# A change to a kernel

A Trainium2 kernel in raw Bass. Each change is traced through the code before it is run; then its result is given, and at the end why.

## The inputs

From the reference program:

~~~python
D_MODEL = 2048
BATCH = 1
SEQ = 256
DEPTH = 2
N_MIXERS = 2
POOL_WINDOWS = (2, 4, 8, 16)
N_POOL_GROUPS = len(POOL_WINDOWS)
POOL_GROUP = D_MODEL // N_POOL_GROUPS
RET_HEADS = 8
RET_QK_DIM = D_MODEL
RET_V_DIM = 2 * D_MODEL
RET_HEAD_QK = RET_QK_DIM // RET_HEADS
RET_HEAD_V = RET_V_DIM // RET_HEADS
RET_CHUNK = 128
ROPE_BASE = 10000.0
D_FF = 4 * D_MODEL
N_POOL_LAYERS = (DEPTH + 1) // 2
N_RET_LAYERS = DEPTH // 2
EPS = 1e-6
ADA_SCALE = 0.5
kernel_name = 'hybrid_pool_retention_adaln_trunk'
_drawn_inputs = setup_inputs
def setup_inputs(seed: int = 0) -> dict:
    key = jax.random.key(seed)
    ks = jax.random.split(key, 13)
    D = D_MODEL
    nrm = jax.random.normal
    x = nrm(ks[0], (BATCH, SEQ, D), jnp.float32)
    c = nrm(ks[1], (BATCH, D), jnp.float32)
    ada_w = nrm(ks[2], (DEPTH, 2, D, 3 * D), jnp.float32) * (ADA_SCALE * D ** -0.5)
    ada_b = nrm(ks[3], (DEPTH, 2, 3 * D), jnp.float32) * 0.02
    norm_g = 1.0 + 0.05 * nrm(ks[4], (DEPTH, 2, D), jnp.float32)
    pool_w = nrm(ks[5], (N_POOL_LAYERS, N_POOL_GROUPS, POOL_GROUP, POOL_GROUP), jnp.float32) * POOL_GROUP ** -0.5
    pool_scale = 1.0 + 0.1 * nrm(ks[6], (N_POOL_LAYERS, D), jnp.float32)
    ret_w_in = nrm(ks[7], (N_RET_LAYERS, D, 2 * RET_QK_DIM + 2 * RET_V_DIM), jnp.float32) * D ** -0.5
    ret_w_out = nrm(ks[8], (N_RET_LAYERS, RET_V_DIM, D), jnp.float32) * RET_V_DIM ** -0.5
    mlp_w1 = nrm(ks[9], (DEPTH, D, D_FF), jnp.float32) * D ** -0.5
    mlp_w2 = nrm(ks[10], (DEPTH, D_FF, D), jnp.float32) * D_FF ** -0.5
    final_g = 1.0 + 0.05 * nrm(ks[11], (D,), jnp.float32)
    return {'x': x, 'c': c, 'ada_w': ada_w, 'ada_b': ada_b, 'norm_g': norm_g,
            'pool_w': pool_w, 'pool_scale': pool_scale, 'ret_w_in': ret_w_in, 'ret_w_out': ret_w_out,
            'mlp_w1': mlp_w1, 'mlp_w2': mlp_w2, 'final_g': final_g}
def setup_inputs(seed=0):
    import zlib
    import numpy as np
    out = dict(_drawn_inputs(seed))
    spreads = {}
    factors = {}
    for name, (base, spread) in spreads.items():
        noise = np.random.default_rng([zlib.crc32(name.encode()), seed]).standard_normal(out[name].shape)
        drawn = base * np.exp(spread * noise) if base else spread * noise
        out[name] = __import__('jax').numpy.asarray(drawn.astype(out[name].dtype))
    for name, factor in factors.items():
        out[name] = (out[name] * factor).astype(out[name].dtype)
    return out
~~~

## The kernel

This version passes the check below. Parts that the changes do not touch are left out, as marked.

~~~python
from contextlib import ExitStack
import numpy as np
import concourse.bass as bass
from concourse import mybir
ALU = mybir.AluOpType
ACT = mybir.ActivationFunctionType
AX_X = mybir.AxisListType.X
F32 = mybir.dt.float32
F32R = mybir.dt.float32r
P = 128
D = 2048
S = 256
TT = S // P
KT = D // P
FF = 4 * D
NB = 512
CH = 8
CK = KT // CH
RING = 4
LEAD = RING
AW = 1024
SEG = KT * D // AW
HEADS = 8
GROUP_HEADS = 4
# ... lines 25 to 29 left out
UNIT = {
    "m1": dict(U=1, E=1, SQ=1),
    "m2": dict(U=1, E=1, XA=1),
    "q": dict(U=1, E=1, RO=1),
    "k": dict(U=1, E=1, RO=1),
    "g": dict(U=1, E=1),
# ... lines 36 to 42 stand in the diff
    def add(self, **more):
        for k, v in more.items():
            self.n[k] += v
    def unit(self, kind):
        self.add(**UNIT[kind])
    def of(self, k):
        per = self.per.get(k, 0)
        return self.n[k] if self.reg is None or per == 0 else self.reg * per + self.n[k]
    def enter(self, reg, per):
        self.reg, self.per, self.kept = reg, per, dict(self.n)
    def leave(self, trips):
        for k in self.NAMES:
            seen = self.n[k] - self.kept[k]
            assert seen <= self.per.get(k, 0), (k, seen, self.per)
            self.n[k] = self.kept[k] + trips * self.per.get(k, 0)
        self.reg, self.per = None, {}
# ... lines 59 to 65 stand in the diff
M_ROUND = dict(U=8, E=8, SQ=4, XA=4, TB=8, TL=8, SB=3)
R_ROUND = dict(U=16, E=20, XA=4, RO=4, TB=16, TL=8, SC=4, Y=4, AD=SEG, SG=1, CS=1, SB=3)
def mlp_round(plan):
    spread, what = plan
    return dict(M_ROUND, AD=sum(spread), SG=1 if what else 0, CS=1 if what == "col" else 0)
MLP_PLAN = {
# ... lines 72 to 83 left out
DVE_STEPS = {3: {1: [("probs", 0)]}, 4: {3: [("norm", 0)]}, 5: {1: [("probs", 1)], 3: [("lo", 0)]},
# ... lines 85 to 87 left out
def program(nc, x_in, c_in, ada_w, ada_b, norm_g, pool_w, pool_scale, ret_w_in, ret_w_out, mlp_w1, mlp_w2,
            final_g, ident_in, cos_in, sin_in, decay_in, rcount_in, out):
    with ExitStack() as ctx:
        def sb(name, shape, dt=F32):
            return ctx.enter_context(nc.sbuf_tensor(name, shape, dt))
        def sem(name):
            return ctx.enter_context(nc.semaphore(name))
        raw = sb("raw", [P, RING, CK, NB])
        w_hi = sb("w_hi", [P, RING, CK, NB], F32R)
# ... lines 97 to 102 stand in the diff
        a_hi = sb("a_hi", [P, KT, S], F32R)
        a_lo = sb("a_lo", [P, KT, S], F32R)
        gate = sb("gate", [P, D])
        ev = sb("ev", [P, 2, TT, NB])
        ident = sb("ident", [P, P])
        ones = sb("ones", [P, P])
        diag = sb("diag", [P, TT, P])
# ... lines 110 to 112 left out
        mod_col = sb("mod_col", [P, 8, KT])
        gain_col = sb("gain_col", [P, 4, KT])
        cond = sb("cond", [P, KT])
# ... lines 116 to 121 left out
        minus_half = sb("minus_half", [P, TT])
        y_stats = sb("y_stats", [P, TT, 6])
        y_mv = sb("y_mv", [P, TT, 2])
        y_var = sb("y_var", [P, TT])
        y_rstd = sb("y_rstd", [P, TT])
        scratch = sb("scratch", [P, 8192 + 384])
        h32 = scratch[:, 0:4096].rearrange("p (k t) -> p k t", k=KT)
        win = [scratch[:, 4096 + 1024 * i:5120 + 1024 * i].rearrange("p (k t) -> p k t", k=4) for i in range(2)]
        layer_scale = scratch[:, 6144:8192]
        hbuf = [scratch[:, 512 * i:512 * (i + 1)].rearrange("p (k t) -> p k t", k=2) for i in range(2)]
# ... lines 132 to 142 left out
        acc = [[ctx.enter_context(nc.psum_tensor(f"acc{p}{t}", [P, NB], F32)) for t in range(TT)] for p in range(2)]
        tb = [ctx.enter_context(nc.psum_tensor(f"tb{i}", [P, NB], F32)) for i in range(2)]
        mod_ps = ctx.enter_context(nc.psum_tensor("mod_ps", [P, NB], F32))
        score_ps = ctx.enter_context(nc.psum_tensor("score_ps", [P, NB], F32))
        raw_in = [sem(f"raw_in{i}") for i in range(RING)]
        ada_in = [sem(f"ada_in{i}") for i in range(RING)]
# ... lines 149 to 157 left out
        ones_set = sem("ones_set")
# ... lines 159 to 167 left out
        tr_done = sem("tr_bank_filled")
        tevac = sem("tr_bank_evacuated")
        tlo = sem("tr_bank_split")
# ... lines 171 to 179 left out
        var_done = sem("y_var_done")
        z_rstd = sem("y_rstd_done")
# ... lines 182 to 188 stand in the diff
        gate_ready = sem("gate_ready")
        gate_part = sem("gate_part")
        gain_ready = sem("gain_ready")
# ... lines 192 to 196 left out
        hhi_done = sem("h_hi_done")
        h_ready = sem("h_ready")
# ... lines 199 to 208 left out
        def _(sp):
            n = Count()
            ada_flat = ada_w.rearrange("i s d (j k) -> (i s) d j k", j=3)
            def load_chunk(c, source):
# ... lines 213 to 226 stand in the diff
                    step = next(s for s in range(CH) if count * (s + 1) // CH > j)
                    behind[min(CH - 1, step + 2)].append(a0 + j)
                for c in range(CH):
# ... lines 230 to 239 left out
            sp.wait_ge(rows_zero, 1)
            sp.dma_start(rows[0:KT, 2, :], c_in.rearrange("b (k p) -> (b k) p", p=P)).then_inc(rows_in, 16)
            sp.dma_start(rows[0:64, 1, :], norm_g.rearrange("i s (k p) -> (i s k) p", p=P)).then_inc(rows_in, 16)
            bias_rows = ada_b.rearrange("i s (j p) -> (i s) j p", p=P)
            for i in range(4):
                sp.dma_start(rows[2 * KT * i:2 * KT * (i + 1), 0, :], bias_rows[i, 0:2 * KT, :]).then_inc(rows_in, 16)
# ... lines 246 to 269 stand in the diff
                    spread, what = plan
                    kept_seg = {(0, 0): 5, (0, 3): 8, (1, 0): 11}.get((layer, first))
                    def group(g, seg):
                        for u in range(M_UNITS):
                            if u < 4:
                                source = rows_of(mlp_w1[layer], bass.ds(g * (4 * NB) + u * NB, NB))
                            else:
                                source = group_rows_of(mlp_w2[layer], g, u - 4)
                            unit(M_KINDS[u], source, seg, sum(spread[:u]), spread[u])
                    if trips == 1:
                        group(first, kept_seg)
                    else:
                        with sp.Fori(0, trips) as r:
                            n.enter(r, mlp_round(plan))
                            group(r + first, (2, r))
                        n.leave(trips)
            def retention():
                with sp.Fori(0, 2) as r:
                    n.enter(r, R_ROUND)
                    for i, kind in enumerate(R_KINDS):
# ... lines 290 to 292 left out
                        else:
                            if kind in "qk":
                                col = r * (2 * NB) + (D * (kind == "k") + pair * NB)
                            else:
                                col = r * (GROUP_HEADS * NB) + (2 * D + 2 * D * (kind == "g") +
# ... lines 298 to 309 left out
        def _(pe):
            n = Count()
            def chunk(c, lhs_hi, lhs_lo, pair, first, last):
                for j in range(CK):
                    for t in range(TT):
                        tok = slice(t * P, (t + 1) * P)
                        for i, (l, w) in enumerate(((lhs_lo, w_hi), (lhs_hi, w_lo), (lhs_hi, w_hi))):
                            mm = nc.tensor.matmul(acc[pair][t][:], l[:, CK * c + j, tok], w[:, c % RING, j, :],
# ... lines 318 to 330 left out
            def transposes(source, split):
                for b in range(2):
                    pe.wait_ge(tevac, n.of("TB") + (b - 1))
                    pe.wait_ge(tlo, n.of("TL"))
                    for j in range(2):
                        for t in range(TT):
                            m = 2 * b + j
                            tr = nc.tensor.transpose(tb[b][:, j * S + t * P:j * S + (t + 1) * P],
                                                     source(t)[:, m * P:(m + 1) * P], ident[:])
                    tr.then_inc(tr_done, 1)
                n.add(TB=2, TL=2 if split else 0)
            def mod_bank_free():
                if n.n["CS"]:
# ... lines 344 to 377 stand in the diff
            for i in range(3):
                tr = nc.tensor.transpose(tb[0][:, i * P:(i + 1) * P], rows[:, i, :], ident[:])
            tr.then_inc(setup_T, 1)
# ... lines 381 to 393 stand in the diff
                        pe.wait_ge(p_lo, gi + 1)
                        if gi >= 2:
# ... lines 396 to 416 stand in the diff
                                    transposes(lambda t: ev[:, pair, t, :], True)
                                hooks[2] = [transpose_squares]
                            if u < 4:
                                unit("m1", u % 2, hooks, (h_hi, h_lo), ready_h)
                            else:
# ... lines 422 to 428 stand in the diff
                        group()
                    else:
                        with pe.Fori(0, trips) as r:
                            n.enter(r, mlp_round(plan))
                            group()
                        n.leave(trips)
            def scores(hd):
                pe.wait_ge(tevac, n.of("TB"))
                if hd:
                    pe.wait_ge(prob_done, n.of("SC"))
                w = (hd % 2) * 2
                for part, q0 in ((0, 0), (1, P)):
                    for j in range(2):
                        mm = nc.tensor.matmul(score_ps[:, part * S:part * S + S - q0],
# ... lines 443 to 446 left out
            def weigh(pair):
                pe.wait_ge(prob_done, n.of("Y") + 1)
                pe.wait_ge(evac, n.of("E") * TT)
# ... lines 450 to 454 left out
            def transpose_rotated():
                pe.wait_ge(rot_done, n.of("RO") * TT)
                transposes(lambda t: rot[:, t, :], False)
            def transpose_z():
                pe.wait_ge(z_done, n.of("Y"))
                transposes(lambda t: ybuf[:, t, :], True)
# ... lines 461 to 467 stand in the diff
                    split0 = n.of("TL")
                    for i, kind in enumerate(R_KINDS):
                        hooks = {}
# ... lines 471 to 474 left out
                        if kind == "m2":
                            unit(kind, i % 2, hooks, (a_hi, a_lo), lambda c: pe.wait_ge(tlo, split0 + (c + 1)))
# ... lines 477 to 485 left out
        def _(act):
            n = Count()
            def hi(c, ahead=0):
                u = n.of("U") + ahead
                if c % 1 == 0:
                    act.wait_ge(raw_in[c % RING], (u * 2 + (c // RING + 1)) * 16)
                if not (n.reg is None and u * CH + c < RING):
                    act.wait_ge(w_used, u * CH + (c - RING + 1))
                nc.scalar.activation(w_hi[:, c % RING], raw[:, c % RING], ACT.Copy).then_inc(hi_ready, 1)
# ... lines 495 to 503 left out
            def evacuate(pair, func, target, counts=True):
                for t in range(TT):
                    nc.scalar.activation(target[:, t, :], acc[pair][t][:], func).then_inc(evac, 1)
                n.add(E=1)
            def evacuate_T(targets, b):
                act.wait_ge(tr_done, n.of("TB") + 1)
                nc.scalar.activation(targets, tb[b][:].rearrange("p (k t) -> p k t", k=2), ACT.Copy).then_inc(tevac, 1)
                n.add(TB=1)
            def squares(block_):
                for t in range(TT):
                    if n.reg is not None or n.of("SB"):
                        act.wait_ge(ssq_done, (n.of("SB") - 1) * TT + t + 1)
                    nc.scalar.activation(sq_junk[:, t, :], x[:, t, block_ * NB:(block_ + 1) * NB], ACT.Square,
                                         accum_out=ssq[:, t, block_:block_ + 1]).then_inc(ssq_done, 1)
# ... lines 518 to 544 stand in the diff
            load_gate_bias(0)
            act.dma_start(layer_scale, pool_scale.to_broadcast([P, D])).then_inc(scale_in, 16)
            act.wait_ge(rows_in, 16 * 6)
            nc.scalar.activation(rows[:, 2, :], rows[:, 2, :], ACT.Silu).then_inc(cond_rows, 1)
# ... lines 549 to 581 stand in the diff
                                        k = 4 * (u - 1) + 2 * b
                                        evacuate_T(a_hi[:, k:k + 2, :], b)
                                hooks[2] = [upper]
                            if u > 4:
                                def block_squares(u=u):
                                    act.wait_ge(x_added, n.of("XA") * TT)
                                    squares(u - 5)
                                hooks[2] = [block_squares]
                            ending[0] = end and u == M_UNITS - 1
                            steps(hooks)
                            unit_done()
                            if u < 4:
                                if u < 2:
                                    act.wait_ge(x_added, (n.of("XA") - (1 - u)) * TT)
                                evacuate(u % 2, ACT.Relu, ev[:, u % 2])
                                for t in range(TT):
                                    act.wait_ge(evac, (n.of("E") - 1) * TT + t + 1)
                                    nc.scalar.activation(ev[:, u % 2, t, :], ev[:, u % 2, t, :],
                                                         ACT.Square).then_inc(sq_done, 1)
                            else:
                                if u >= 6:
                                    act.wait_ge(x_added, (n.of("XA") - 1) * TT)
                                evacuate(u % 2, ACT.Copy, ev[:, u % 2])
                            n.unit(M_KINDS[u])
                            n.add(E=-1)
                    if trips == 1:
                        group(layer == 1 and first == 3)
                    else:
                        with act.Fori(0, trips) as r:
                            n.enter(r, mlp_round(plan))
                            group(False)
                        n.leave(trips)
            def between():
                act.wait_ge(x_added, n.of("XA") * TT)
                squares(3)
            def retention():
# ... lines 618 to 624 stand in the diff
                        hooks = {s: [lambda what=w, i=i: step(what, i) for w in ws]
                                 for s, ws in ACT_STEPS.get(i, {}).items()}
                        if i > 12:
                            def block_squares(i=i):
                                act.wait_ge(x_added, n.of("XA") * TT)
# ... lines 630 to 633 left out
                        if i < 2:
                            act.wait_ge(x_added, (n.of("XA") - (1 - i)) * TT)
                        elif i in (2, 8):
                            act.wait_ge(rot_done, (n.of("RO") - 1) * TT)
# ... lines 638 to 647 left out
            def step(what, i):
                if what[0] in ("q", "k"):
                    target = qT if what[0] == "q" else kT
# ... lines 651 to 676 left out
            for t in range(TT):
                nc.scalar.activation(x[:, t, :], x[:, t, :], ACT.Copy, scale=rstd[:, t:t + 1]).then_inc(xn_done, 1)
        @block.vector
        def _(dve):
            n = Count()
            def lo(c, ahead=0):
# ... lines 683 to 700 stand in the diff
                done = 0
                for s in range(CH):
                    if s < CH - LEAD:
                        lo(s + LEAD)
# ... lines 705 to 711 left out
            def columns(index):
                dve.wait_ge(col_mm, n.of("CS") + 1)
# ... lines 714 to 737 left out
            def mean_square():
# ... lines 739 to 743 left out
                nc.vector.tensor_scalar(meansq[:], ssum[:], 1.0 / D, EPS, ALU.mult, ALU.add).then_inc(ms_done, 1)
# ... lines 745 to 750 left out
            def gains():
                m = n.n["NO"]
                dve.wait_ge(col_used, 2 * (m + 1))
                nc.vector.scalar_tensor_tensor(out=gain_col[:, m, :], in0=mod_col[:, 2 * m + 1, :], scalar=1.0,
# ... lines 755 to 805 stand in the diff
            for gi, w in enumerate(WINDOWS):
                h = h32[:, 4 * gi:4 * gi + 4, :]
                cur, at, s = h, 0, 1
                at = 0
                while s < w:
# ... lines 811 to 815 left out
                    cur, at, s = dst, 1 - at, 2 * s
# ... lines 817 to 819 left out
                pool_op(nc.vector.scalar_tensor_tensor(out=p, in0=cur, scalar=1.0 / w, in1=h, op0=ALU.mult,
                                                       op1=ALU.subtract))
                own()
                pool_op(nc.vector.tensor_tensor(p[:, :, :w], cur[:, :, :w], rcount[:, :, :w], ALU.mult), 1)
                own()
# ... lines 825 to 837 stand in the diff
                dve.wait_ge(gate_ready, b + 1)
# ... lines 839 to 872 stand in the diff
                                        lower_T(4 * (u - 1) + 2 * b, b)
                                hooks[2] = [lower]
                            steps(hooks, sum(spread[:u]), spread[u], end and u == M_UNITS - 1)
                            if u >= 4:
                                if what == "now":
                                    gate_block(u - 4)
                                    dve.wait_ge(gate_ready, n.of("GB"))
                                add_block(u % 2, u - 4)
                            n.unit(M_KINDS[u])
                        n.add(SB=3)
                        if what == "col":
                            columns(bass.ds(r + 4, 1))
                    if trips == 1:
                        group(0, layer == 1 and first == 3)
                    else:
                        with dve.Fori(0, trips) as r:
                            n.enter(r, mlp_round(plan))
                            group(r, False)
                        n.leave(trips)
            def rotate(p, i):
                for t in range(TT):
                    src = ev[:, p, t, :].rearrange("p (h i) -> p h i", h=2)
# ... lines 895 to 909 left out
            def step(what, r):
                name, hd = what
# ... lines 912 to 918 left out
                elif name == "norm":
# ... lines 920 to 922 left out
                    for t in range(TT):
                        dve.wait_ge(ret_in, 48)
                        dve.wait_ge(bn_done, n.of("Y") * TT + (t + 1))
                        nc.vector.bn_aggr(y_mv[:, t, :], y_stats[:, t, :]).then_inc(mv_done, 1)
                    dve.wait_ge(mv_done, (n.of("Y") + 1) * TT)
                    nc.vector.tensor_scalar(y_var[:], y_mv[:, :, 1], EPS, None, ALU.add).then_inc(var_done, 1)
                    for t in range(TT):
                        nc.vector.scalar_tensor_tensor(out=ybuf[:, t, :], in0=ybuf[:, t, :], scalar=y_mv[:, t, 0:1],
                                                       in1=ev[:, 0, t, :], op0=ALU.subtract,
                                                       op1=ALU.mult).then_inc(z_mul, 1)
                    n.add(E=1, Y=1)
                else:
                    for b in range(2):
# ... lines 936 to 942 stand in the diff
                dve.wait_ge(ret_in, 48)
                with dve.Fori(0, 2) as r:
                    n.enter(r, R_ROUND)
                    for i, kind in enumerate(R_KINDS):
                        hooks = {s: [lambda w=w: step(w, r) for w in ws] for s, ws in DVE_STEPS.get(i, {}).items()}
# ... lines 948 to 970 left out
            for t in range(TT):
                dve.wait_ge(xn_done, t + 1)
                nc.vector.tensor_tensor(x[:, t, :], x[:, t, :], final_gain, ALU.mult).then_inc(o_ready, 1)
# ... lines 974 to 1027 stand in the diff
    ident = np.eye(P, dtype=np.float32)
    inv = np.float32(10000.0) ** (-np.arange(0, 2 * P, 2, dtype=np.float32) / np.float32(2 * P))
    ang = (np.arange(S, dtype=np.float32)[:, None] * inv[None, :]).astype(np.float64)
# ... lines 1031 to 1058 left out
~~~

## The check

Each version is built for the chip and then run in the instruction-level simulator with its race detector on. The run must end, and the outputs must be finite and agree with the reference within bounds. A version can fail by a data race, a semaphore race, a deadlock, NaN or inf, wrong values, a read of memory that it has not written, or a refusal by the build. The simulator fills memory that was never written with NaN and refuses most reads of bytes that still belong to an earlier tile.

## Change 1, to the kernel above

~~~diff
--- before.py
+++ after.py
@@ -36,7 +36,7 @@
     "v": dict(U=1, E=1),
 }
 class Count:
-    NAMES = ("U", "E", "SQ", "XA", "RO", "TB", "TL", "SC", "Y", "AD", "SG", "CS", "GB", "NO", "HT", "SB")
+    NAMES = ("U", "E", "SQ", "XA", "RO", "TB", "TL", "SC", "Y", "AD", "AP", "SH", "SG", "CS", "GB", "NO", "HT", "SB")
     def __init__(self):
         self.n = {k: 0 for k in self.NAMES}
         self.reg, self.per = None, {}
@@ -59,7 +59,7 @@
 M_KINDS = ["m1"] * 4 + ["m2"] * 4
 PAIR = ["q", "k", "g", "v", "g", "v"]
 R_KINDS = PAIR * 2 + ["m2"] * 4
-ADA_GATE_NOW = ([8, 6, 6, 6, 6, 0, 0, 0], "now")
+ADA_GATE_NOW = ([5, 5, 5, 5, 4, 4, 4, 0], "now")
 ADA_COL = ([4] * 8, "col")
 ADA_GATE_KEPT = ([5, 5, 5, 5, 4, 4, 4, 0], "kept")
 ADA_NONE = ([0] * 8, None)
@@ -97,6 +97,7 @@
         w_lo = sb("w_lo", [P, RING, CK, NB], F32R)
         ada_raw = sb("ada_raw", [P, RING, AW])
         ada_acc = sb("ada_acc", [P, D])
+        ada_row = sb("ada_row", [P, 2, NB])
         x = sb("x", [P, TT, D])
         h_hi = sb("h_hi", [P, KT, S], F32R)
         h_lo = sb("h_lo", [P, KT, S], F32R)
@@ -182,7 +183,9 @@
         z_mul = sem("z_gated")
         z_done = sem("z_scaled")
         ada_done = sem("ada_done")
-        acc_clear = sem("ada_acc_clear")
+        ada_pe = sem("ada_rows_multiplied")
+        row_ready = sem("ada_row_ready")
+        row_half = sem("ada_row_half_summed")
         col_mm = sem("col_summed")
         col_used = sem("mod_col_ready")
         gate_mm = sem("gate_summed")
@@ -213,14 +216,26 @@
                 if n.reg is not None or CH * n.of("U") + c >= RING:
                     sp.wait_ge(lo_ready, n.of("U") * CH + (c - RING + 1))
                 sp.dma_start(raw[:, c % RING], source).then_inc(raw_in[c % RING], 16)
-            def load_ada(seg, a):
-                if n.reg is not None or n.of("AD") >= RING:
+            def load_ada(seg, a, shared=False):
+                if shared:
+                    if a % 2:
+                        if n.n["AP"] >= 2:
+                            sp.wait_ge(ada_pe, n.n["AP"] - 1)
+                    elif n.n["AD"] >= 2:
+                        sp.wait_ge(ada_done, n.n["AD"] - 1)
+                elif n.reg is None and n.n["AD"] < n.n["AP"] + RING:
+                    sp.wait_ge(ada_done, n.n["AP"])
+                    sp.wait_ge(ada_pe, n.n["AP"])
+                else:
                     sp.wait_ge(ada_done, n.of("AD") - (RING - 1))
                 norm, part = (seg // 3, seg % 3) if isinstance(seg, int) else seg
-                src = ada_flat[norm, (a // 2) * P:(a // 2 + 1) * P, bass.ds(part, 1),
-                               (a % 2) * AW:(a % 2 + 1) * AW].rearrange("p j k -> p (j k)")
+                src = ada_flat[norm, (a % KT) * P:(a % KT + 1) * P, bass.ds(part, 1),
+                               (a // KT) * AW:(a // KT + 1) * AW].rearrange("p j k -> p (j k)")
                 sp.dma_start(ada_raw[:, a % RING], src).then_inc(ada_in[a % RING], 16)
-                n.add(AD=1)
+                if shared and a % 2:
+                    n.add(AP=1)
+                else:
+                    n.add(AD=1)
             def unit(kind, source, seg, a0, count):
                 behind = {c: [] for c in range(CH)}
                 for j in range(count):
@@ -246,24 +261,24 @@
             sp.dma_start(ident[:], ident_in).then_inc(const_in, 16)
             sp.dma_start(rcount[:], rcount_in).then_inc(const_in, 16)
             for a in range(RING):
-                load_ada(0, a)
+                load_ada(0, a, True)
             for t in range(TT):
                 sp.dma_start(x[:, t, :], x_in[0, t * P:(t + 1) * P, :]).then_inc(x_loaded, 16)
             for a in range(RING, SEG):
-                load_ada(0, a)
+                load_ada(0, a, True)
             for a in range(SEG):
-                load_ada(1, a)
+                load_ada(1, a, True)
             pool_rows = rows_of(pool_w.rearrange("l g c n -> (l g c) n"), slice(0, NB))
             for c in range(RING):
                 load_chunk(c, pool_rows(c))
             for a in range(SEG):
-                load_ada(2, a)
+                load_ada(2, a, True)
             for a in range(SEG):
-                load_ada(3, a)
+                load_ada(3, a, True)
                 if a % 4 == 3 and a < 16:
                     load_chunk(RING + a // 4, pool_rows(RING + a // 4))
             for a in range(SEG):
-                load_ada(4, a)
+                load_ada(4, a, True)
             n.add(U=1)
             def mlp(layer):
                 for first, trips, plan in MLP_PLAN[layer]:
@@ -344,34 +359,67 @@
                     pe.wait_ge(col_used, n.of("CS"))
                 if n.n["GB"]:
                     pe.wait_ge(gate_ready, n.of("GB"))
-            def column_sums():
+            def ada_rows(seg, a0, a1):
+                for a in range(a0 + 1, a1, 2):
+                    k = a % KT
+                    if k == 1 and n.n["AP"]:
+                        pe.wait_ge(row_ready, n.n["AP"] // CH)
+                    pe.wait_ge(ada_in[a % RING], (seg * (SEG // RING) + a // RING + 1) * 16)
+                    for j in range(2):
+                        mm = nc.tensor.matmul(score_ps[32 * j:32 * j + 1, :], cond[:, k:k + 1],
+                                              ada_raw[:, a % RING, j * NB:(j + 1) * NB], start=k == 1,
+                                              stop=k == KT - 1)
+                    mm.then_inc(ada_pe, 1)
+                    n.add(AP=1)
+            def column_sums(shared=False):
                 pe.wait_ge(ada_done, n.of("AD"))
+                if shared:
+                    pe.wait_ge(row_ready, n.n["AP"] // CH)
                 mod_bank_free()
-                for k in range(KT):
-                    mm = nc.tensor.matmul(mod_ps[:, k:k + 1], ada_acc[:, k * P:(k + 1) * P], ones[:, 0:1],
-                                          start=True, stop=True)
+                for j in range(2):
+                    if j and shared:
+                        mm.then_inc(row_half, 1)
+                        pe.wait_ge(row_half, n.n["SH"] + 1)
+                        n.add(SH=1)
+                    for k in range(KT):
+                        if k // 4 % 2 == j:
+                            mm = nc.tensor.matmul(mod_ps[:, k:k + 1], ada_acc[:, k * P:(k + 1) * P], ones[:, 0:1],
+                                                  start=True, stop=not shared)
+                            if shared:
+                                mm = nc.tensor.matmul(mod_ps[:, k:k + 1],
+                                                      ada_row[32 * j:32 * j + 1, k // 8, k % 4 * P:(k % 4 + 1) * P],
+                                                      ones[32 * j:32 * j + 1, 0:1], start=False, stop=True)
                 mm.then_inc(col_mm, 1)
                 n.add(CS=1)
-            def gate_sum(b):
-                pe.wait_ge(ada_done, n.of("AD"))
+            def gate_sum(b, chunks, shared=False):
+                pe.wait_ge(ada_done, chunks)
+                if shared:
+                    pe.wait_ge(row_ready, n.n["AP"] // CH)
                 mod_bank_free()
-                nc.tensor.matmul(mod_ps[:], ones[:], ada_acc[:, b * NB:(b + 1) * NB], start=True,
-                                 stop=True).then_inc(gate_mm, 1)
+                mm = nc.tensor.matmul(mod_ps[:], ones[:], ada_acc[:, b * NB:(b + 1) * NB], start=True,
+                                      stop=not shared)
+                if shared:
+                    at = 32 * (b % 2)
+                    mm = nc.tensor.matmul(mod_ps[:], ones[at:at + 1, :], ada_row[at:at + 1, b // 2, :],
+                                          start=False, stop=True)
+                mm.then_inc(gate_mm, 1)
                 n.add(GB=1)
-            def norm():
+            def norm_fill(f):
+                if n.of("TB") >= 2:
+                    pe.wait_ge(tevac, n.of("TB") - 1)
+                if f < 2 and n.of("TL"):
+                    pe.wait_ge(tlo, n.of("TL"))
+                for j in range(2):
+                    for t in range(TT):
+                        k = 2 * f + j
+                        tr = nc.tensor.matmul(tb[f % 2][:, j * S + t * P:j * S + (t + 1) * P],
+                                              x[:, t, k * P:(k + 1) * P], diag[:, t, :], start=True, stop=True)
+                tr.then_inc(tr_done, 1)
+                n.add(TB=1)
+            def norm(banks=KT // 2):
                 pe.wait_ge(diag_ready, n.of("NO") + 1)
-                for f in range(KT // 2):
-                    if n.of("TB") >= 2:
-                        pe.wait_ge(tevac, n.of("TB") - 1)
-                    if f < 2 and n.of("TL"):
-                        pe.wait_ge(tlo, n.of("TL"))
-                    for j in range(2):
-                        for t in range(TT):
-                            k = 2 * f + j
-                            tr = nc.tensor.matmul(tb[f % 2][:, j * S + t * P:j * S + (t + 1) * P],
-                                                  x[:, t, k * P:(k + 1) * P], diag[:, t, :], start=True, stop=True)
-                    tr.then_inc(tr_done, 1)
-                    n.add(TB=1)
+                for f in range(banks):
+                    norm_fill(f)
                 n.add(NO=1)
             pe.wait_ge(const_in, 32)
             pe.wait_ge(cond_rows, 1)
@@ -381,13 +429,16 @@
             pe.wait_ge(ones_set, 1)
             pe.wait_ge(setup_col, 1)
             for seg in range(2):
-                n.add(AD=SEG)
-                column_sums()
+                ada_rows(seg, 0, SEG)
+                n.add(AD=SEG // 2)
+                column_sums(True)
             norm()
-            n.add(AD=SEG)
+            ada_rows(2, 0, SEG)
+            n.add(AD=SEG // 2)
             for b in range(4):
-                gate_sum(b)
+                gate_sum(b, n.n["AD"], True)
             for gi in range(4):
+                ada_rows(3, gi * CH, (gi + 1) * CH)
                 for c in (2 * gi, 2 * gi + 1):
                     pe.wait_ge(lo_ready, c + 1)
                     if c == 2 * gi:
@@ -396,21 +447,24 @@
                             pe.wait_ge(evac, (gi - 1) * TT)
                     chunk(c, a_hi, a_lo, gi % 2, c == 2 * gi, c == 2 * gi + 1)
             n.add(U=1, E=4)
-            n.add(AD=SEG)
-            column_sums()
-            n.add(AD=SEG)
-            column_sums()
+            n.add(AD=SEG // 2)
+            column_sums(True)
+            ada_rows(4, 0, SEG)
+            n.add(AD=SEG // 2)
+            column_sums(True)
             def ready_h(c):
                 pe.wait_ge(h_ready, n.n["HT"] - CH + c + 1)
             def mlp(layer):
-                norm()
+                norm(2)
                 n.add(HT=CH)
                 for first, trips, plan in MLP_PLAN[layer]:
                     spread, what = plan
                     def group():
-                        split0 = n.of("TL")
+                        split0, ada0 = n.of("TL"), n.of("AD")
                         for u in range(M_UNITS):
                             hooks = {}
+                            if first == 0 and u == 0:
+                                hooks = {f - 2: [lambda f=f: norm_fill(f)] for f in range(2, KT // 2)}
                             if 1 <= u <= 4:
                                 def transpose_squares(pair=(u - 1) % 2):
                                     pe.wait_ge(sq_done, n.of("SQ") * TT)
@@ -422,7 +476,7 @@
                                 unit("m2", u % 2, hooks, (a_hi, a_lo), lambda c: pe.wait_ge(tlo, split0 + (c + 1)))
                             n.add(AD=spread[u])
                             if what == "now" and u >= 4:
-                                gate_sum(u - 4)
+                                gate_sum(u - 4, ada0 + (SEG // 2 if u < 6 else SEG))
                         if what == "col":
                             column_sums()
                     if trips == 1:
@@ -461,7 +515,7 @@
             def retention():
                 norm()
                 for b in range(4):
-                    gate_sum(b)
+                    gate_sum(b, n.of("AD"))
                 n.add(HT=CH)
                 with pe.Fori(0, 2) as r:
                     n.enter(r, R_ROUND)
@@ -518,27 +572,33 @@
                 n.add(SB=1)
             def unit_done():
                 act.wait_ge(w_used, (n.of("U") + 1) * CH)
-            def norm(target_of):
+            def norm_evac(f, target):
+                act.wait_ge(tr_done, n.of("TB") + 1)
                 k0 = n.n["NO"]
-                act.wait_ge(gain_ready, k0 + 1)
-                for f in range(KT // 2):
-                    act.wait_ge(tr_done, n.of("TB") + 1)
-                    target = target_of(f)
-                    for j in range(2):
-                        k = 2 * f + j
-                        h = nc.scalar.activation(target[:, j, :], tb[f % 2][:, j * S:(j + 1) * S], ACT.Identity,
-                                                 bias=mod_col[:, 2 * k0, k:k + 1], scale=gain_col[:, k0, k:k + 1])
-                    h.then_inc(tevac, 1)
-                    n.add(TB=1)
-                n.add(NO=1)
-            def norm_by_banks():
-                h0 = n.n["HT"]
-                def target_of(f):
-                    if f >= 2:
-                        act.wait_ge(h_ready, h0 + f - 1)
-                    return hbuf[f % 2]
-                norm(target_of)
-                n.add(HT=CH)
+                for j in range(2):
+                    k = 2 * f + j
+                    h = nc.scalar.activation(target[:, j, :], tb[f % 2][:, j * S:(j + 1) * S], ACT.Identity,
+                                             bias=mod_col[:, 2 * k0, k:k + 1], scale=gain_col[:, k0, k:k + 1])
+                h.then_inc(tevac, 1)
+                n.add(TB=1)
+                if f == KT // 2 - 1:
+                    n.add(NO=1)
+            def norm_bank(f):
+                if f == 0:
+                    act.wait_ge(gain_ready, n.n["NO"] + 1)
+                if f >= 2:
+                    act.wait_ge(h_ready, n.n["HT"] + f - 1)
+                norm_evac(f, hbuf[f % 2])
+                if f == KT // 2 - 1:
+                    n.add(HT=CH)
+            def ada_rows():
+                n.add(AP=CH)
+                act.wait_ge(ada_pe, n.n["AP"])
+                half = n.n["AP"] // CH % 2 ^ 1
+                for j in range(2):
+                    row = nc.scalar.activation(ada_row[32 * j:32 * j + 1, half, :], score_ps[32 * j:32 * j + 1, :],
+                                               ACT.Copy)
+                row.then_inc(row_ready, 1)
             def load_gate_bias(seg):
                 row = ada_b.rearrange("i s k -> (i s) k")[seg:seg + 1, 2 * D:3 * D]
                 act.dma_start(gate[:], row.to_broadcast([P, D])).then_inc(bias_in, 16)
@@ -549,33 +609,49 @@
             act.wait_ge(x_loaded, 16 * TT)
             for b in range(4):
                 squares(b)
-            norm(lambda f: h32[:, 2 * f:2 * f + 2, :])
+            for half in range(4):
+                ada_rows()
+            act.wait_ge(gain_ready, 1)
+            for f in range(KT // 2):
+                norm_evac(f, h32[:, 2 * f:2 * f + 2, :])
             for c in range(LEAD):
                 hi(c)
             for gi in range(4):
                 act.wait_ge(p_ready, gi + 1)
                 nc.scalar.activation(a_hi[:, 4 * gi:4 * gi + 4, :], win[(gi + 1) % 2], ACT.Copy).then_inc(p_hi, 1)
-            for c in range(LEAD, CH):
-                hi(c)
+                if gi % 2:
+                    ada_rows()
             for gi in range(4):
+                if gi < 2:
+                    hi(LEAD + 2 * gi)
+                    hi(LEAD + 2 * gi + 1)
+                if gi == 3:
+                    ada_rows()
                 act.wait_ge(w_used, 2 * gi + 2)
                 if gi >= 2:
                     act.wait_ge(x_added, (gi - 1) * TT)
                 evacuate(gi % 2, ACT.Copy, ev[:, gi % 2])
+                if gi == 0:
+                    ada_rows()
             act.wait_ge(x_added, 4 * TT)
             n.add(XA=4)
             load_gate_bias(1)
             for b in range(4):
                 squares(b)
+            for half in range(2):
+                ada_rows()
             for c in range(LEAD):
                 hi(c, 1)
             n.add(U=1)
             def mlp(layer):
-                norm_by_banks()
+                for f in range(3):
+                    norm_bank(f)
                 for first, trips, plan in MLP_PLAN[layer]:
                     def group(end):
                         for u in range(M_UNITS):
                             hooks = {}
+                            if first == 0 and u == 0:
+                                hooks = {f - 3: [lambda f=f: norm_bank(f)] for f in range(3, KT // 2)}
                             if 1 <= u <= 4:
                                 def upper(u=u):
                                     for b in range(2):
@@ -618,7 +694,8 @@
                 act.dma_start(decay, decay_in).then_inc(ret_in, 16)
                 act.dma_start(cos, cos_in).then_inc(ret_in, 16)
                 act.dma_start(sin, sin_in).then_inc(ret_in, 16)
-                norm_by_banks()
+                for f in range(KT // 2):
+                    norm_bank(f)
                 with act.Fori(0, 2) as r:
                     n.enter(r, R_ROUND)
                     for i, kind in enumerate(R_KINDS):
@@ -683,18 +760,24 @@
                 dve.wait_ge(hi_ready, (n.of("U") + ahead) * CH + (c + 1))
                 nc.vector.tensor_tensor(w_lo[:, c % RING], raw[:, c % RING], w_hi[:, c % RING].bitcast(F32),
                                         ALU.subtract).then_inc(lo_ready, 1)
-            def ada(a):
-                if a < 2:
-                    dve.wait_ge(acc_clear, n.of("SG") + 1)
+            def ada(a, shared=False):
+                k, half = a % KT, a // KT
+                if k:
+                    dve.wait_ge(ada_done, n.of("AD"))
+                dve.wait_ge(ada_in[a % RING], (ada_round() + (a // RING + 1)) * 16)
+                part = ada_acc[:, half * AW:(half + 1) * AW]
+                if k:
+                    nc.vector.scalar_tensor_tensor(out=part, in0=ada_raw[:, a % RING], scalar=cond[:, k:k + 1],
+                                                   in1=part, op0=ALU.mult, op1=ALU.add).then_inc(ada_done, 1)
                 else:
-                    dve.wait_ge(ada_done, n.of("AD") - 1)
-                dve.wait_ge(ada_in[a % RING], (ada_round() + (a // RING + 1)) * 16)
-                part = ada_acc[:, (a % 2) * AW:(a % 2 + 1) * AW]
-                nc.vector.scalar_tensor_tensor(out=part, in0=ada_raw[:, a % RING], scalar=cond[:, a // 2:a // 2 + 1],
-                                               in1=part, op0=ALU.mult, op1=ALU.add).then_inc(ada_done, 1)
+                    nc.vector.tensor_scalar(part, ada_raw[:, a % RING], cond[:, k:k + 1], None,
+                                            ALU.mult).then_inc(ada_done, 1)
                 n.add(AD=1)
-                if a == SEG - 1:
+                if a == SEG - (2 if shared else 1):
                     n.add(SG=1)
+            def ada_even(a0, a1):
+                for a in range(a0, a1, 2):
+                    ada(a, True)
             def ada_round():
                 return n.of("SG") * (SEG // RING)
             def steps(hooks, a0, count, end=False):
@@ -755,51 +838,42 @@
                                                in1=norm_col[:, m, :], op0=ALU.add,
                                                op1=ALU.mult).then_inc(gain_ready, 1)
                 n.add(NO=1)
-            def split_h():
-                h0 = n.n["HT"]
-                def lower(f):
-                    dve.wait_ge(hhi_done, h0 + f + 1)
-                    nc.vector.tensor_tensor(h_lo[:, 2 * f:2 * f + 2, :], hbuf[f % 2],
-                                            h_hi[:, 2 * f:2 * f + 2, :].bitcast(F32),
-                                            ALU.subtract).then_inc(h_ready, 1)
-                for f in range(KT // 2):
-                    dve.wait_ge(tevac, n.of("TB") + 1)
-                    n.add(TB=1)
-                    nc.vector.tensor_copy(h_hi[:, 2 * f:2 * f + 2, :], hbuf[f % 2]).then_inc(hhi_done, 1)
-                    if f:
-                        lower(f - 1)
-                lower(KT // 2 - 1)
-                n.add(HT=CH)
+            def split_h(f):
+                own = n.n["HT"] + f + 1
+                dve.wait_ge(tevac, n.of("TB") + 1)
+                n.add(TB=1)
+                nc.vector.tensor_copy(h_hi[:, 2 * f:2 * f + 2, :], hbuf[f % 2]).then_inc(hhi_done, 1)
+                dve.wait_ge(hhi_done, own)
+                nc.vector.tensor_tensor(h_lo[:, 2 * f:2 * f + 2, :], hbuf[f % 2],
+                                        h_hi[:, 2 * f:2 * f + 2, :].bitcast(F32), ALU.subtract).then_inc(h_ready, 1)
+                if f == KT // 2 - 1:
+                    n.add(HT=CH)
             dve.wait_ge(setup_T, 1)
             nc.vector.tensor_copy(bias_col[:].rearrange("p s k -> p (s k)"), tb[0][:, 0:P])
             nc.vector.tensor_copy(norm_col[:].rearrange("p s k -> p (s k)"), tb[0][:, P:P + 4 * KT])
             nc.vector.tensor_copy(cond[:], tb[0][:, 2 * P:2 * P + KT]).then_inc(setup_col, 1)
             dve.wait_ge(setup_col, 1)
-            for a in range(8):
-                ada(a)
+            ada_even(0, 16)
             mean_square()
-            for a in range(8, 16):
-                ada(a)
+            ada_even(16, 24)
             diagonals()
-            for a in range(16, SEG):
-                ada(a)
+            ada_even(24, SEG)
             columns(slice(0, 1))
-            for a in range(SEG):
-                ada(a)
+            ada_even(0, SEG)
             columns(slice(1, 2))
             gains()
             for c in range(LEAD):
                 lo(c)
             n.add(TB=CH)
             pool_count = [0]
-            gate_chunks = iter(range(SEG))
+            gate_chunks = iter(range(0, SEG, 2))
             def pool_op(ins, behind=1):
                 ins.then_inc(pool_step, 1)
                 pool_count[0] += 1
                 for _ in range(behind):
                     a = next(gate_chunks, None)
                     if a is not None:
-                        ada(a)
+                        ada(a, True)
             def own():
                 dve.wait_ge(pool_step, pool_count[0])
             dve.wait_ge(tevac, CH)
@@ -825,13 +899,13 @@
                 nc.vector.tensor_tensor(p[:, :, :w], p[:, :, :w], h[:, :, :w], ALU.subtract).then_inc(p_ready, 1)
                 ada_next = next(gate_chunks, None)
                 if ada_next is not None:
-                    ada(ada_next)
+                    ada(ada_next, True)
                 dve.wait_ge(p_hi, gi + 1)
                 nc.vector.tensor_tensor(a_lo[:, 4 * gi:4 * gi + 4, :], p,
                                         a_hi[:, 4 * gi:4 * gi + 4, :].bitcast(F32), ALU.subtract).then_inc(p_lo, 1)
                 dve.wait_ge(p_lo, gi + 1)
             for a in gate_chunks:
-                ada(a)
+                ada(a, True)
             dve.wait_ge(scale_in, 16)
             for b in range(4):
                 gate_block(b)
@@ -839,34 +913,35 @@
                 blk = slice(b * NB, (b + 1) * NB)
                 nc.vector.tensor_tensor(gate[:, blk], gate[:, blk], layer_scale[:, blk], ALU.mult).then_inc(gate_part, 1)
             dve.wait_ge(gate_part, 4)
-            for c in range(LEAD, CH):
-                for a in range(4 * (c - LEAD), 4 * (c - LEAD) + 4):
-                    ada(a)
-                lo(c)
+            for g in range(2):
+                ada_even(CH * g, CH * (g + 1))
+                lo(LEAD + 2 * g)
+                lo(LEAD + 2 * g + 1)
             for gi in range(4):
                 add_block(gi % 2, gi)
                 n.add(E=1, XA=1)
-                for a in range(16 + 4 * gi, 20 + 4 * gi):
-                    ada(a)
+                if gi < 2:
+                    ada_even(CH * (gi + 2), CH * (gi + 3))
             columns(slice(2, 3))
             mean_square()
-            for a in range(8):
-                ada(a)
+            ada_even(0, 8)
             diagonals()
-            for a in range(8, SEG):
-                ada(a)
+            ada_even(8, SEG)
             for c in range(LEAD):
                 lo(c, 1)
             columns(slice(3, 4))
             n.add(U=1)
             def mlp(layer):
                 gains()
-                split_h()
+                for f in range(3):
+                    split_h(f)
                 for first, trips, plan in MLP_PLAN[layer]:
                     spread, what = plan
                     def group(r, end):
                         for u in range(M_UNITS):
                             hooks = {}
+                            if first == 0 and u == 0:
+                                hooks = {f - 3: [lambda f=f: split_h(f)] for f in range(3, KT // 2)}
                             if 1 <= u <= 4:
                                 def lower(u=u):
                                     for b in range(2):
@@ -936,7 +1011,8 @@
                         lower_T(4 * hd + 2 * b, b)
             def retention():
                 gains()
-                split_h()
+                for f in range(KT // 2):
+                    split_h(f)
                 for b in range(4):
                     gate_block(b)
                 dve.wait_ge(gate_ready, n.of("GB"))
@@ -974,54 +1050,21 @@
         @block.gpsimd
         def _(pool):
             n = Count()
-            def clear():
-                if n.n["GB"]:
-                    pool.wait_ge(gate_mm, n.of("GB"))
-                pool.wait_ge(col_mm, n.of("CS"))
-                nc.gpsimd.memset(ada_acc[:], 0.0).then_inc(acc_clear, 1)
             def inverse_root():
                 pool.wait_ge(ms_done, n.n["NO"] + 1)
                 nc.gpsimd.tensor_tensor(rstd[:], meansq[:], minus_half[:], ALU.pow).then_inc(rstd_done, 1)
                 n.add(NO=1)
             nc.gpsimd.memset(rows[:], 0.0).then_inc(rows_zero, 1)
-            nc.gpsimd.memset(ada_acc[:], 0.0).then_inc(acc_clear, 1)
             nc.gpsimd.memset(ones[:], 1.0).then_inc(ones_set, 1)
             nc.gpsimd.memset(minus_half[:], -0.5).then_inc(half_set, 1)
             pool.wait_ge(half_set, 1)
-            inverse_root()
-            for seg in range(2):
-                n.add(CS=1)
-                clear()
-            n.add(GB=4)
-            clear()
-            n.add(CS=1)
-            clear()
-            inverse_root()
-            n.add(CS=1)
-            clear()
-            def mlp(layer):
-                for first, trips, plan in MLP_PLAN[layer]:
-                    what = plan[1]
-                    for _ in range(trips):
-                        if what == "now":
-                            n.add(GB=4)
-                            clear()
-                        if what == "col":
-                            n.add(CS=1)
-                            clear()
+            for _ in range(3):
                 inverse_root()
-            mlp(0)
-            n.add(GB=4)
-            clear()
+            for hd in range(HEADS):
+                pool.wait_ge(var_done, hd + 1)
+                nc.gpsimd.tensor_tensor(y_rstd[:], y_var[:], minus_half[:], ALU.pow).then_inc(z_rstd, 1)
             for _ in range(2):
-                for hd in range(GROUP_HEADS):
-                    pool.wait_ge(var_done, n.of("Y") + 1)
-                    nc.gpsimd.tensor_tensor(y_rstd[:], y_var[:], minus_half[:], ALU.pow).then_inc(z_rstd, 1)
-                    n.add(Y=1)
-                n.add(CS=1)
-                clear()
-            inverse_root()
-            mlp(1)
+                inverse_root()
 _INS = ["x", "c", "ada_w", "ada_b", "norm_g", "pool_w", "pool_scale", "ret_w_in", "ret_w_out", "mlp_w1", "mlp_w2",
         "final_g"]
 def tables():
~~~

### Trace

1. Hunks in order.
- `Count` gains `AP` and `SH`.
- `ADA_GATE_NOW` spread becomes [5,5,5,5,4,4,4,0].
- New `ada_row` [P,2,NB], 4 KiB per partition.
- `acc_clear` goes; `ada_pe`, `row_ready`, `row_half` come.
- `load_ada`: slot waits are split by parity; the chunk is row block `a % KT`, half `a // KT`.
- SP: segments 0 to 4 are shared.
- PE: `ada_rows` into `score_ps` partitions 0 and 32, two-part `column_sums` and `gate_sum`, `norm_fill`.
- PE setup, pool phase, `norm(2)` with hooks, and the "now" gate wait `ada0 + 16` or `+ 32`.
- ACT: `norm_bank`, `ada_rows` copying `score_ps` to `ada_row`, reordered `hi`.
- DVE: `ada` overwrites at `k == 0`, `ada_even`, `split_h(f)`.
- Pool: every `clear()` is removed.

2. SP ring waits in shared mode. Slots 0 and 2 serve DVE, slots 1 and 3 serve PE. For a=4, AD=2 and the wait is `ada_done` >= 1, which is chunk 0 in slot 0. For a=5, AP=2 and `ada_pe` >= 1 is chunk 1. After five segments AD=AP=80. The next four loads (AD 80 to 83 < 84) wait for both semaphores at 80. At AD=84 the wait is `ada_done` >= 81, the first unshared chunk, slot 0. The slots are protected. The `ada_in` target (seg·8 + a//4 + 1)·16 matches 8 loads per slot per segment, and DVE's `SG` advances at a=30.

3. Row path. `score_ps[32j]` receives 8 odd chunks per half, `start=k == 1`, `stop=k == 15`. Output partitions 0 and 32 are different quadrants. The Trainium skill, "PSUM — Partial Sum Buffer", states that groups in different quadrants of one bank are independent. At `k == 1` PE waits for `row_ready` >= AP//8, so the prior copy is complete. ACT computes `half = AP // 8 % 2 ^ 1`: AP=8 gives 0, AP=16 gives 1. ACT calls number 4+2+1+1+2 = 10 = 80/8. Before ACT overwrites `ada_row` half 0 at AP=24, it waits for `ada_pe` >= 24, raised by matmuls after segment 0's `column_sums`, and matmuls complete in program order.

4. Column mapping. Column block k covers half k//8, j = k//4%2, offset k%4·128, as indexed. Each pair is start then accumulate on one column, with `row_half` separating the row tiles j=0 and j=1. `cond` is read after `pe.wait_ge(setup_col, 1)`. The arithmetic agrees with the load layout.

5. The removed `clear()` held `pool.wait_ge(gate_mm, n.of("GB"))` and `pool.wait_ge(col_mm, n.of("CS"))`, and old `ada` waited on `acc_clear` for a<2. These ordered each new write of `ada_acc` after PE's reads. What orders the `k == 0` overwrite now? It waits only on `ada_in`, so each segment start needs an earlier wait on the DVE queue.
- Segments 1, 2, 4 and 5 start after `columns(...)`, which has `dve.wait_ge(col_mm, n.of("CS") + 1)`. In program order: `columns(slice(0,1))`, then segment 1; `columns(slice(1,2))`, then the gate chunks; `columns(slice(2,3))`, then `ada_even(0, 8)`; `columns(slice(3,4))`, then mlp.
- Segment 3 follows four `gate_block(b)` and `dve.wait_ge(gate_ready, b + 1)`. The body of `gate_block` is left out.
- In "col" groups and retention rounds, `columns` ends the round before the next a=0; the retention tail is left out.

6. The "now" group. Cumulative spread is 5,10,15,20,24,28,32. Chunk 16 (k=0, half 1) falls in u=3. `gate_sum(0)` after u=4 waits `ada0 + 16` and reads columns 0:512; DVE meanwhile writes 1024:2048, disjoint bytes. `gate_sum(2)` after u=6 waits `ada0 + 32`, reached in DVE's steps for u=6, before its `gate_block(2)`. SP places a chunk behind weight chunk at most 7 of the same unit, whose load waits only on `lo_ready` for chunk 3. The next group starts after `dve.wait_ge(gate_ready, n.of("GB"))` for b=3. No cycle shows here.

7. The "kept" segment. `kept_seg` maps (0,3) to segment 8, which is the gate of norm 2, consumed by `gate_sum(b, n.of("AD"))` in PE `retention`. DVE `retention` runs four `gate_block(b)` and `dve.wait_ge(gate_ready, n.of("GB"))` before the loop whose a=0 overwrites. That wait closes the overwrite, given the gate blocks follow `gate_mm`.

8. DVE against itself on `ada_acc`. For k>0 the wait is `ada_done` >= AD, all earlier chunks. For k=0 there is no such wait. Chunk 16 writes half 1, last written by the previous segment's chunk 30 or 31. Chunk 2 (or 1) of the current segment already waited for all earlier increments. Chunk 0 writes half 0, last written before that segment's half 1 waits. Both are ordered.

9. Pool phase, looking for a cycle. SP order: segment 2, segment 3 with weight chunks 4 to 7 after a=3,7,11,15, then segment 4. Chunk 4 needs `lo_ready` >= 1, from DVE's `lo(0)` before pooling. PE needs `row_ready` 5 at a=17 of segment 2; ACT gives it at gi=1 after `p_ready` 2. DVE's even chunk 20 needs SP past a=19 (AP=41, `ada_pe` >= 40) and only later odd loads need PE past 17. Before `p_ready` 2, DVE has consumed about 3+1 chunks for w=2 and 4 for w=4, up to a≈14 to 16; exact counts are left out. Load 16 needs only `ada_pe` up to 38. `row_ready` 5 needs `ada_pe` 40, chunk 15, independent of `p_ready` 2. The second call at gi=3 needs `ada_pe` 48; load 31 waits `ada_pe` 46, and load 30 waits `ada_done` for chunk 26. DVE before `p_ready` 4 has issued 3+1+4+1+5+1 = 15 or more, covering chunk 28. It resolves.

10. Segment 3. ACT: hi4, hi5, evacuate 0, `ada_rows` (56), hi6, hi7, evacuates 1 and 2, `ada_rows` (64). PE gi=1 issues a=9 to 15, giving 56, without evacuation. PE gi=2 waits `row_ready` 7 and `lo_ready` 5; DVE `lo(4)` follows `ada_even(0,8)`. `lo(6)` needs hi6, after `ada_pe` 56; load 15 needs `ada_done` for chunk 10 via load 14, given before `lo(6)`. Loads 20 onward need DVE's `ada_even(16,24)` after `add_block(0,0)`, needing evacuate 0 only. Evacuate 2 waits `x_added` 2, met. `ada_even(24,32)` follows `add_block(1,1)`. Segment 4: ACT's squares need `x_added` 8, then its rows; DVE chunks 0 to 6 precede `diagonals`. No cycle.

11. Norm hooks. PE fills f=2 to 7 at hooks 0 to 5 of u=0; `tevac` >= TB−1 frees bank f%2. ACT evacuates 0 to 2 up front, then f at hook f−3. Fill 2 sits at PE hook 0 and needs only evacuation 0, plus at most `h_ready` 1. ACT bank 3 waits `h_ready` HT+2 and fill 3. `hi(4)` in `mlp(0)` waits `w_used` 9, chunk 0 of that unit, needing `split_h(0)`. `NO` and `HT` advance at f=7, so `k0` stays fixed; hook 2 for u=0 is not overwritten. `ready_h` uses HT−8+c+1 after `n.add(HT=CH)`. `norm_fill` inside a `Fori` would repeat; `kept_seg` key (0,0) and (1,0) indicate `first == 0` groups carry a kept segment, the `trips == 1` branch; `MLP_PLAN` is left out. The hook position inside `steps` is also left out.

12. Pool. Roots: 3 before retention heads, 2 after, equal to the old 1+1+1, then 1+1. `var_done` hd+1 runs 1 to 8. ACT's `score_ps` reads end before `scores`, via `row_ready` 10 in `column_sums(True)`.

13. Weighing. No certain fault follows from the printed lines. The riskiest new access is the `k == 0` overwrite of `ada_acc`, closed by `dve.wait_ge(col_mm, n.of("CS") + 1)` and the `gate_ready` waits. Residual risks: the shared `gate_sum` and column pairs write `mod_ps` from a full-row and a one-row matmul with queue order only, and the extra 4 KiB cannot be totalled. The forecast is a pass.

Verdict before the run: it passes the check (chance of passing: 62 in 100).

### Result

The version passed the check.

## Why change 1 passed

A near version failed with a data race:

~~~text
PsumBankConflict: PSUM bank conflict (core 0): PE WRITE(mod_ps) and the earlier PE WRITE(mod_ps) both use PSUM bank 6, partitions 0-31, and nothing orders them: the earlier instruction is PE instruction #43 and engine PE is only synchronized with PE instructions through #35. PSUM collision: two Tensor Engine matmuls from different row tiles (stationary operands at SBUF partitions 0 and 32, tiling mode 32x128) write the same PSUM bank quadrant (partitions 0-127 and 0-127) without ordering. The PE array runs different row tiles of one tiling mode concurrently; on trn2 this is NRT error 1004 (PSUM_COLLISION) at 4 or more fp32 columns per matmul and silently wrong sums at 1-2 columns.
[cut]
~~~

From that version to this one:

~~~diff
--- before.py
+++ after.py
@@ -37,5 +37,5 @@
 }
 class Count:
-    NAMES = ("U", "E", "SQ", "XA", "RO", "TB", "TL", "SC", "Y", "AD", "AP", "SG", "CS", "GB", "NO", "HT", "SB")
+    NAMES = ("U", "E", "SQ", "XA", "RO", "TB", "TL", "SC", "Y", "AD", "AP", "SH", "SG", "CS", "GB", "NO", "HT", "SB")
     def __init__(self):
         self.n = {k: 0 for k in self.NAMES}
@@ -186,4 +186,5 @@
         ada_pe = sem("ada_rows_multiplied")
         row_ready = sem("ada_row_ready")
+        row_half = sem("ada_row_half_summed")
         col_mm = sem("col_summed")
         col_used = sem("mod_col_ready")
@@ -376,11 +377,17 @@
                     pe.wait_ge(row_ready, n.n["AP"] // CH)
                 mod_bank_free()
-                for k in range(KT):
-                    mm = nc.tensor.matmul(mod_ps[:, k:k + 1], ada_acc[:, k * P:(k + 1) * P], ones[:, 0:1],
-                                          start=True, stop=not shared)
-                    if shared:
-                        at, m = 32 * (k // 4 % 2), k % 4
-                        mm = nc.tensor.matmul(mod_ps[:, k:k + 1], ada_row[at:at + 1, k // 8, m * P:(m + 1) * P],
-                                              ones[at:at + 1, 0:1], start=False, stop=True)
+                for j in range(2):
+                    if j and shared:
+                        mm.then_inc(row_half, 1)
+                        pe.wait_ge(row_half, n.n["SH"] + 1)
+                        n.add(SH=1)
+                    for k in range(KT):
+                        if k // 4 % 2 == j:
+                            mm = nc.tensor.matmul(mod_ps[:, k:k + 1], ada_acc[:, k * P:(k + 1) * P], ones[:, 0:1],
+                                                  start=True, stop=not shared)
+                            if shared:
+                                mm = nc.tensor.matmul(mod_ps[:, k:k + 1],
+                                                      ada_row[32 * j:32 * j + 1, k // 8, k % 4 * P:(k % 4 + 1) * P],
+                                                      ones[32 * j:32 * j + 1, 0:1], start=False, stop=True)
                 mm.then_inc(col_mm, 1)
                 n.add(CS=1)
~~~

The fragile place is `column_sums(True)` on PE. Each column of `mod_ps` gets a full matmul from `ada_acc` and then a one-row matmul whose stationary operand is `ada_row[32 * j:32 * j + 1, ...]`, at SBUF partition 0 or 32. These are two row tiles writing one bank.

The rule comes from the message and from the Trainium skill, "PSUM — Partial Sum Buffer": TensorE writes from different row tiles of one tiling mode into one bank × quadrant run concurrently, so queue order does not separate them. The two sources agree.

The near version looped `for k in range(KT)` with `at, m = 32 * (k // 4 % 2), k % 4`. The tile changed at k=4, 8 and 12 with no wait. The message names operands at partitions 0 and 32 writing `mod_ps`, likely one of the k=0 to 3 row matmuls against the k=4 one.

This version groups the eight columns of j=0 (k=0–3, 8–11) first, then `mm.then_inc(row_half, 1)` and `pe.wait_ge(row_half, n.n["SH"] + 1)`, then j=1. Matmuls complete in order, so the increment on the last one covers the group. In `gate_sum`, the tile alternates with `b % 2`, and `mod_bank_free()` waits on `gate_ready` between calls. Behaviour on the chip: not run.

The trace in hindsight. Step 4 decided it: `row_half` separates the row tiles. Step 13 ranked the `ada_acc` overwrite as riskier than this pair.

Step 8 holds: every chunk with k>0 waits for all earlier `ada_done` increments, so both `k == 0` writes are ordered. Step 9's "3+1 chunks for w=2" is an estimate that the printed code cannot confirm: only two `pool_op` calls are printed plus `ada_next`; the window ops are left out.

Steps 5, 7, 9 and 11 rested on left-out lines (`gate_block`, the window ops, `steps`, `MLP_PLAN`). The result settles the 4 KiB space doubt and, in the simulator, the queue-ordered full-row and one-row pairs on `mod_ps`.

To carry over. When a change adds matmuls of one tiling mode whose stationary operands start at different 32-partition offsets and write the same PSUM bank quadrant, check that a wait that covers the last matmul of one row tile, or an explicit drain, comes before the other tile's first matmul.
